# Hybrid state-space and attention layer with product-key expert lookup

A Trainium2 kernel in raw Bass, and a series of changes to it. Each change is traced through the code, then its result is given.

The Sync engine streams weight pieces through a ring of four buffers; the Scalar engine copies each into `w_hi`, the Vector engine forms the remainder `w_lo`, and the Tensor engine multiplies both parts in `products(s)`. One step index s drives the Scalar, Vector and Tensor engines, and each fits side work (convolution, state space, attention, norms) around the pieces through its `beside` functions. Each full-row norm (k = 0 to 3) takes row sums of squares into `stat`, then `mean`, `root` and `inverse`, passed between Scalar and Vector engines by counting semaphores. Near the end the Vector engine picks 16 experts for each of 8 heads, and Pool stages the picks and has the rows gathered into 8 slots. All order between engines comes from semaphore counts that only rise.

## The inputs

The reference program's inputs, by name, type and shape:

~~~text
x: float32 [1, 256, 2048]
p: float32 [1, 1, 256, 256]
positions: int32 [1, 256]
norm1_g: float32 [1, 2048]
w_in: float32 [1, 2048, 15424]
conv_w: float32 [1, 5, 3072]
conv_b: float32 [1, 3072]
a_log_f: float32 [1, 32]
a_log_b: float32 [1, 32]
dt_bias_f: float32 [1, 32]
dt_bias_b: float32 [1, 32]
d_skip: float32 [1, 32]
ssd_norm_g: float32 [1, 2048]
q_norm_g: float32 [1, 64]
k_norm_g: float32 [1, 64]
lam_q1: float32 [1, 64]
lam_k1: float32 [1, 64]
lam_q2: float32 [1, 64]
lam_k2: float32 [1, 64]
subln_g: float32 [1, 128]
w_ssd_br: float32 [1, 2048, 2048]
w_att_br: float32 [1, 2048, 2048]
w_out: float32 [1, 2048, 2048]
norm2_g: float32 [1, 2048]
peer_wq: float32 [1, 2048, 2048]
peer_keys: float32 [1, 8, 2, 128, 128]
peer_u: float32 [1, 16384, 2048]
peer_v: float32 [1, 16384, 2048]
norm3_g: float32 [1, 2048]
ple_gate_w: float32 [1, 2048, 2048]
ple_up_w: float32 [1, 256, 2048]
~~~

## The kernel

This version passes the check below. Parts that the changes do not touch are left out, as marked.

~~~python
from contextlib import ExitStack
import concourse.bass as bass
import numpy as np
from concourse import mybir
F32 = mybir.dt.float32
F32R = mybir.dt.float32r
I32 = mybir.dt.int32
U32 = mybir.dt.uint32
ALU = mybir.AluOpType
ACT = mybir.ActivationFunctionType
AX = mybir.AxisListType
P = 128
D = 2048
TT = 2
S = TT * P
KC = D // P
SSD_HEADS, SSD_DIM, GROUPS, STATE = 32, 64, 4, 128
HPG = SSD_HEADS // GROUPS
CONV_K = 5
XBC = (D + 2 * GROUPS * STATE) // P
ATT_HEADS, ATT_DIM = 16, 64
EXPERT_HEADS, NKEYS, TOPK = 8, 128, 16
PICKS = EXPERT_HEADS * TOPK
PLE = 256
EPS = 1e-6
LAM_INIT = 0.2
SCALE = ATT_DIM ** -0.5
LOWEST = -3.0e38
SLOTS = 8
NB = 512
PIECE = 2 * NB
RING = 4
AHEAD = 2
STAGES = [("xbc", 6), ("q", 4), ("k", 4), ("v", 4), ("z", 4), ("gates", 8),
          ("ssd_out", 4), ("att_out", 4), ("w_out", 4), ("peer_q", 4), ("ple_gate", 4)]
FIRST = {}
# ... lines 37 to 40 left out
BLOCKS = _n
PIECES = 8 * BLOCKS
# ... lines 43 to 46 left out
O_NORM = 219
Y_NORM = 179
X_NORM = 339
KEYS_0 = 350
TURNS = {1: FIRST["ssd_out"], 2: FIRST["att_out"], 3: FIRST["w_out"], 4: FIRST["peer_q"]}
G1, GS, G2, G3, GA, CW = 0, 16, 32, 48, 64, 65
CB = CW + XBC * CONV_K
COLS = CB + XBC
R_DTB, R_ALOG, R_DSKIP, R_QG, R_KG, R_LAM, R_INV = 0, 64, 128, 160, 224, 288, 544
ROWS = 576
class Steps:
    def __init__(self, eng, sem):
        self.eng, self.sem, self.n = eng, sem, 0
    def mark(self, ins):
        ins.then_inc(self.sem, 1)
        self.n = self.n + 1
# ... lines 63 to 72 left out
def build(nc, x, wall, wdt_in, cols, rows, pos, g2, keys_t, peer_u, peer_v, p_t, ple_up, out):
    ctx = ExitStack()
    with ctx:
        def sb(name, shape, dt=F32):
            return ctx.enter_context(nc.sbuf_tensor(name, shape, dt))
        def sem(name):
            return ctx.enter_context(nc.semaphore(name))
# ... lines 80 to 116 left out
        v16, i16, i16f, sc16, ps16, psf, ef, esum, picks, gate, dots = carve(
            0, (KC, TOPK), (KC, TOPK), (KC, TOPK), (EXPERT_HEADS, TOPK), (EXPERT_HEADS, TOPK),
            (2, PICKS), (2, PICKS), (2, EXPERT_HEADS), (TT, PICKS), (TT, PICKS), (TT, PICKS))
        i16, ps16, picks = i16.bitcast(U32), ps16.bitcast(U32), picks.bitcast(I32)
        PS = ctx.enter_context(nc.psum_tensor("PS", [P, 8 * NB], F32))
        def blk(first, n=1):
            return work[:, first * D:(first + n) * D]
        def bank(b, n=1):
            return PS[:, b * NB:(b + n) * NB]
        def tiles(v):
            return v.rearrange("p (t d) -> p t d", t=TT)
        def by_block(v):
            return v.rearrange("p (b t n) -> p b t n", t=TT, n=NB)
        small_in = sem("small_in")
        x_in = [sem(f"x_in{t}") for t in range(TT)]
        masks = sem("masks")
        raw_in = [sem(f"raw_in{k}") for k in range(RING)]
        hi_split = sem("hi_split")
        lo_split = sem("lo_split")
        used = sem("used")
        banks_free = sem("banks_free")
        own_act = sem("own_act")
        own_dve = sem("own_dve")
        own_pool = sem("own_pool")
        squares = sem("squares")
        means = sem("means")
        roots = sem("roots")
        inverses = sem("inverses")
        h_ready = sem("h_ready")
# ... lines 146 to 255 left out
        JUNK = [7, 3, 0, 0]
# ... lines 257 to 268 left out
        def read_out(s, j=1):
            if s % 8 != j or s < 8:
                return None, 0, 0
            n = s // 8 - 1
            name = [m for m, k in STAGES if FIRST[m] <= n][-1]
            return name, n - FIRST[name], n % 2
        block = ctx.enter_context(nc.Block())
        @block.sync
        def _(sp):
            for t in range(TT):
                sp.dma_start(x_sb[:, t, :], x[t]).then_inc(x_in[t], 16)
            for k in range(RING):
                sp.dma_start(w_raw[:, k, :], wall[k]).then_inc(raw_in[k], 16)
            with sp.Fori(1, PIECES // RING) as g:
                for k in range(RING):
                    sp.wait_ge(lo_split, RING * g - RING + k + 1)
                    sp.dma_start(w_raw[:, k, :], wall[bass.ds(RING * g + k, 1)]
                                 .rearrange("o p n -> (o p) n")).then_inc(raw_in[k], 16)
            with sp.Fori(0, D // NB) as b:
                sp.wait_ge(out_ready, b + 1)
                sp.dma_start(out[:, :, bass.ds(b * NB, NB)].rearrange("t p n -> p t n"),
                             x1[:, :, bass.ds(b * NB, NB)]).then_inc(stored, 16)
            sp.wait_ge(stored, 16 * (D // NB))
        @block.gpsimd
        def _(pool):
# ... lines 294 to 343 left out
            for t in range(TT):
                pool.dma_start(x1[:, t, :], x[t]).then_inc(x_again, 16)
            pool.dma_start(g2_sb, g2[0:1, :].to_broadcast([P, D])).then_inc(g2_in, 16)
            pool.dma_start(blk(6), keys_t).then_inc(keys_in, 16)
            pool.wait_ge(h2_ready, 1)
            done = 0
            for t in range(TT):
                for table in (peer_u, peer_v):
                    with pool.Fori(0, PICKS // (2 * SLOTS)) as i:
                        for half in range(2):
                            first = done + half * SLOTS + 2 * SLOTS * i
                            pool.wait_ge(row_free, first + 1)
                            if table is peer_u and half == 0:
                                pool.wait_ge(picked, EXPERT_HEADS * t + i + 1)
                            pool.tensor_copy(staged[:, half * SLOTS:(half + 1) * SLOTS],
                                             picks[:, t, bass.ds(i * 2 * SLOTS + half * SLOTS, SLOTS)])\
                                .then_inc(indices_staged, 1)
                            pool.wait_ge(indices_staged, done // SLOTS + 2 * i + half + 1)
                            for s in range(SLOTS):
                                pool.wait_ge(row_free, first + s + 1)
                                if done == 0 and half == 0 and s == 6:
                                    pool.wait_ge(key_sum, 4)
                                pool.sem_inc(gathers_due, 1)
# ... lines 367 to 372 left out
                    if done == PICKS:
                        pool.wait_ge(picked, TT * EXPERT_HEADS)
                        pool.dma_start(blk(10, 2), ple_up).then_inc(ple_in, 16)
                        pool.dma_start(small[:, 0:2 * S], p_t).then_inc(ple_in, 16)
        @block.scalar
        def _(act):
# ... lines 379 to 384 left out
            def hi(n):
                act.wait_ge(raw_in[n % RING], 16 * (n // RING + 1))
                act.wait_ge(used, n + 1)
                if n == RING - 1:
                    act.wait_ge(dt_sum, 1)
                act.activation(w_hi[:, n % RING, :], w_raw[:, n % RING, :], ACT.Copy).then_inc(hi_split, 1)
            def square(k, t, src):
                if t:
                    act.wait_ge(own_act, k + 1)
                ins = act.activation(bank(0, 4) if (k, t) == (3, 0) else blk(JUNK[k]), src[:, t, :],
                                     ACT.Square, accum_out=stat[:, k, 0, t:t + 1])
                ins.then_inc(squares if t else own_act, 1)
            def root(k):
                act.wait_ge(means, k + 1)
                act.activation(stat[:, k, 2, :], stat[:, k, 1, :], ACT.Sqrt).then_inc(roots, 1)
            def gain(k, c):
                at = GA if k == 2 else {0: G1, 1: GS, 4: G2, 5: G3}[k] + c
                return colc[:, at:at + 1]
            def turn(k, m):
                act.wait_ge(turned, 8 * k + m + 1)
                if k == 3:
                    act.activation(act_hi[:, 2 * m:2 * m + 2, :],
                                   bank(4 + m % 4).rearrange("p (c s) -> p c s", c=2), ACT.Copy)\
                        .then_inc(turned_hi, 1)
                    return
                for c in range(2):
                    ins = act.activation(act_hi[:, 2 * m + c, :], bank(4 + m % 4)[:, c * S:(c + 1) * S],
                                         ACT.Copy, scale=gain(k, 2 * m + c))
                ins.then_inc(turned_hi, 1)
            def xbc_rows(b, parity):
                act.wait_ge(pad_zero, 2)
                for m in range(2):
                    act.activation(pad[:, 4 * parity + 2 * m:4 * parity + 2 * m + 2, 2:2 + S],
                                   bank(2 * parity + m).rearrange("p (m s) -> p m s", m=2),
                                   ACT.Copy).then_inc(banks_free, 1)
            def beside_xbc(s):
                if s == 2:
                    act.wait_ge(dt_abs, 1)
                    act.activation(dtt[:, 1, :], dtt[:, 1, :], ACT.Exp, scale=-1.0).then_inc(dt_exp, 1)
                    act.activation(aexp, rowc[:, R_ALOG:R_ALOG + 64], ACT.Exp).then_inc(dt_exp, 1)
                if s == 10:
                    act.wait_ge(dec_sum, 1)
                    act.activation(ex, bank(4)[:, 0:4 * SSD_HEADS].rearrange("p (k h) -> p k h", k=4),
                                   ACT.Exp).then_inc(dec_exp, 1)
                if s == 18:
                    act.wait_ge(lam_sum, 1)
                    act.activation(lam[:, 0:2], lam[:, 0:2], ACT.Exp).then_inc(lam_exp, 1)
                    act.wait_ge(angles, 1)
                    act.activation(ang[:, 0:2], ang[:, 0:2], ACT.Sin).then_inc(sines, 1)
                if s % 8 == 7 and s > 8:
                    b = s // 8 - 1
                    act.wait_ge(conved, b + 1)
                    act.activation(xbc[:, 4 * b:4 * b + 4, :], conv[:, 4 * (b % 2):4 * (b % 2) + 4, :],
                                   ACT.Silu).then_inc(silued, 1)
            def beside_ssd(s):
                for m in (2 * (s - XT_0 - 1), 2 * (s - XT_0 - 1) + 1):
                    if 0 <= m < 10:
                        act.wait_ge(xt_turned, m + 1)
                        t, q = m % 2, m // 2
                        act.activation(xt[:, t, q * NB:(q + 1) * NB] if q < 4 else bt[:, t, :],
                                       bank(4 + m % 4), ACT.Copy).then_inc(xt_out, 1)
                n, at = ssd_step(s)
                if 0 <= n < 8 and at in (1, 5):
                    r = at // 4
                    act.wait_ge(seg_sum, 2 * n + r + 1)
                    if n:
                        act.wait_ge(y_sum, n)
                    for q in range(2):
                        ins = act.activation(em[:, r, 4 * q:4 * q + 4, :],
                                             bank(4 + q).rearrange("p (h l) -> p h l", h=4), ACT.Exp)
                    ins.then_inc(seg_exp, 1)
                if 0 <= n < 8 and at == 6:
                    act.wait_ge(state_sum, n + 1)
                    act.activation(hs, bank(7), ACT.Copy).then_inc(state_out, 1)
                n, at = norm_step(s)
                if 0 <= n < 16:
                    if at == 0:
                        if n:
                            act.wait_ge(head_ms, n)
                        act.activation(sq, head_src(n), ACT.Square).then_inc(head_sq, 1)
                    if at == 2:
                        act.wait_ge(head_ms, n + 1)
                        act.activation(hstat[:, 2, 0:8], hstat[:, 1, 0:8], ACT.Sqrt).then_inc(head_rt, 1)
            def beside_att(s):
# ... lines 469 to 487 left out
                if 0 <= t < TT and at == 0:
# ... lines 489 to 491 left out
                    act.activation(o_sq.rearrange("p (b n) -> p b n", b=4), qkv[:, 0:4, t, :],
                                   ACT.Square).then_inc(head_sq, 1)
                if 0 <= t < TT and at == 2:
                    act.wait_ge(head_ms, 17 + t)
# ... lines 496 to 501 left out
            def beside(s):
# ... lines 503 to 533 left out
                if s in (X_NORM, X_NORM + 2):
                    act.wait_ge(banks_free, 4 + 2 * FIRST["peer_q"])
                    square(2, (s - X_NORM) // 2, x1)
                if s == X_NORM + 6:
# ... lines 538 to 543 left out
            def key_rows(b):
# ... lines 545 to 547 left out
                if b >= 2:
                    act.wait_ge(picked, 2 * b - 2)
                for t, dst in ((0, scores_0[:, b % 2]), (1, scores_1[:, b])):
                    act.activation(dst, bank(4 + 2 * (b % 2) + t).rearrange("p (n k) -> p n k", n=4),
                                   ACT.Copy, scale=stat[:, 2, 3, t:t + 1]).then_inc(key_out, 1)
            def pq_rows(b, parity):
                if b == 0:
                    act.wait_ge(head_ms, 18)
                if b >= 2:
                    act.wait_ge(key_sum, b - 1)
                for m in range(2):
                    act.activation(pq[:, b % 2, 2 * m:2 * m + 2, :],
                                   bank(2 * parity + m).rearrange("p (m s) -> p m s", m=2), ACT.Copy)\
                        .then_inc(banks_free, 1)
            for n in range(AHEAD):
                hi(n)
            act.wait_ge(x_in[0], 16)
            square(0, 0, x_sb)
            act.wait_ge(small_in, 64)
            act.activation(w_hi[:, RING - 1, :], wdt, ACT.Copy).then_inc(dt_hi, 1)
            root(0)
            for m in range(8):
                turn(0, m)
            for s in range(8 * FIRST["ple_gate"]):
                hi(s + AHEAD)
                beside(s)
            act.wait_ge(used, RING + 8 * FIRST["ple_gate"])
            pq_rows(3, 1)
            key_rows(3)
            def turn5(t):
                for m in range(4):
                    act.wait_ge(turned, 40 + 4 * t + m + 1)
                    for c in range(4):
                        ins = act.activation(act_hi[:, 4 * m + c, t * P:(t + 1) * P],
                                             bank(4 + m)[:, c * P:(c + 1) * P], ACT.Copy,
                                             scale=gain(5, 4 * m + c))
                    ins.then_inc(turned_hi, 1)
            for t in range(TT):
                act.wait_ge(top_sub, (t + 1) * EXPERT_HEADS)
                act.activation(gate[:, t, :], gate[:, t, :], ACT.Exp).then_inc(top_exp, 1)
                act.wait_ge(row_free, SLOTS + (2 * t + 1) * PICKS)
                act.activation(dots[:, t, :], dots[:, t, :], ACT.Gelu).then_inc(gelued, 1)
                if t == 0:
                    for b in range(D // NB):
                        act.wait_ge(ple_sum, b + 1)
                        act.activation(up_sb[:, b], tiles(bank(2 * (b % 2), 2)), ACT.Copy).then_inc(ple_out, 1)
                    act.wait_ge(row_free, SLOTS + 2 * PICKS)
                    turn5(0)
                    act.wait_ge(ple_out, 4)
                    square(3, 0, x1)
            act.wait_ge(row_free, SLOTS + 4 * PICKS)
            turn5(1)
            square(3, 1, x1)
            for s in range(8 * FIRST["ple_gate"], PIECES + 8):
                if s + AHEAD < PIECES:
                    hi(s + AHEAD)
                if s == 8 * FIRST["ple_gate"] + 3:
                    root(3)
                name, b, parity = read_out(s, 1)
                if name == "ple_gate":
                    act.wait_ge(used, RING + 8 * (s // 8))
                    if b == 0:
# ... lines 610 to 612 left out
                    for t in range(TT):
                        act.activation(g_ple[:, parity, t, :], bank(2 * parity + t), ACT.Sigmoid,
                                       scale=stat[:, 3, 3, t:t + 1]).then_inc(banks_free, 1)
        @block.vector
        def _(dve):
            own = Steps(dve, own_dve)
            dve.sem_inc(row_free, SLOTS)
            def step(ins):
                own.mark(ins)
                own.wait()
            def lo(n):
                dve.wait_ge(hi_split, n + 1)
                dve.tensor_tensor(w_lo[:, n % RING, :], w_raw[:, n % RING, :],
                                  w_hi[:, n % RING, :].bitcast(F32), ALU.subtract).then_inc(lo_split, 1)
            def mean(k):
                if k == 0:
                    dve.wait_ge(own_act, 1)
                else:
                    dve.wait_ge(squares, k)
                dve.tensor_scalar(stat[:, k, 1, :], stat[:, k, 0, :], 1.0 / D, EPS, ALU.mult, ALU.add)\
                    .then_inc(means, 1)
            def inverse(k):
                dve.wait_ge(roots, k + 1)
                dve.reciprocal(stat[:, k, 3, :], stat[:, k, 2, :]).then_inc(inverses, 1)
                dve.wait_ge(inverses, k + 1)
            def gain(k, c):
                at = GA if k == 2 else {0: G1, 1: GS, 4: G2, 5: G3}[k] + c
                return colc[:, at:at + 1]
            def turn(k, m):
                dve.wait_ge(turned_hi, 8 * k + m + 1)
                if k == 3:
                    dve.tensor_tensor(act_lo[:, 2 * m:2 * m + 2, :],
                                      bank(4 + m % 4).rearrange("p (c s) -> p c s", c=2),
                                      act_hi[:, 2 * m:2 * m + 2, :].bitcast(F32), ALU.subtract)\
                        .then_inc(turned_lo, 1)
                    return
                for c in range(2):
                    ins = dve.scalar_tensor_tensor(
                        out=act_lo[:, 2 * m + c, :], in0=bank(4 + m % 4)[:, c * S:(c + 1) * S],
                        scalar=gain(k, 2 * m + c), in1=act_hi[:, 2 * m + c, :].bitcast(F32),
                        op0=ALU.mult, op1=ALU.subtract)
                ins.then_inc(turned_lo, 1)
            def dt_before():
                dve.wait_ge(dt_sum, 1)
                step(dve.tensor_tensor(dtt[:, 0, :].rearrange("p (t h) -> p t h", t=TT),
                                       bank(4)[:, 0:TT * 64].rearrange("p (t h) -> p t h", t=TT),
                                       rowc[:, R_DTB:R_DTB + 64].unsqueeze(1).to_broadcast([P, TT, 64]),
                                       ALU.add))
                dve.scalar_tensor_tensor(out=dtt[:, 1, :], in0=dtt[:, 0, :], scalar=-1.0, in1=dtt[:, 0, :],
                                         op0=ALU.mult, op1=ALU.max).then_inc(dt_abs, 1)
            def dt_and_a():
                dve.wait_ge(dt_exp, 2)
                s_, s2, p_ = dtt[:, 2, :], dtt[:, 3, :], dtt[:, 4, :]
                step(dve.tensor_scalar(s2, dtt[:, 1, :], 2.0, None, ALU.add))
                step(dve.reciprocal(p_, s2))
                step(dve.tensor_tensor(s_, dtt[:, 1, :], p_, ALU.mult))
                step(dve.tensor_tensor(s2, s_, s_, ALU.mult))
                step(dve.tensor_scalar(p_, s2, 1.0 / 17, None, ALU.mult))
                for k in range(7, 0, -1):
                    step(dve.scalar_tensor_tensor(out=p_, in0=p_, scalar=1.0 / (2 * k + 1), in1=s2,
                                                  op0=ALU.add, op1=ALU.mult))
                step(dve.scalar_tensor_tensor(out=p_, in0=p_, scalar=1.0, in1=s_, op0=ALU.add, op1=ALU.mult))
                step(dve.tensor_scalar(s2, dtt[:, 0, :], 0.0, None, ALU.max))
                step(dve.scalar_tensor_tensor(out=dtv.rearrange("p t h -> p (t h)"), in0=p_, scalar=2.0,
                                              in1=s2, op0=ALU.mult, op1=ALU.add))
                for t in range(TT):
                    ins = dve.scalar_tensor_tensor(out=av[:, t, :], in0=dtv[:, t, :], scalar=-1.0,
                                                   in1=aexp, op0=ALU.mult, op1=ALU.mult)
                ins.then_inc(a_ready, 1)
            def rotary_angles(k):
                C1, C2 = 6.28125, 0.0019350051879882812
                C3 = 6.283185307179586 - C1 - C2
                MAGIC, PI = 1.5 * 2.0 ** 23, 3.1415925
# ... lines 686 to 723 left out
            def conv_chunk(b, m):
# ... lines 725 to 728 left out
                for tap in range(CONV_K):
                    w = colc[:, CW + CONV_K * ch + tap:CW + CONV_K * ch + tap + 1]
                    if tap == 0:
                        ins = dve.tensor_scalar(conv[:, k, :], pad[:, k, 0:S], w,
                                                colc[:, CB + ch:CB + ch + 1], ALU.mult, ALU.add)
                    else:
                        own.wait()
                        ins = dve.scalar_tensor_tensor(out=conv[:, k, :], in0=pad[:, k, tap:tap + S],
                                                       scalar=w, in1=conv[:, k, :],
                                                       op0=ALU.mult, op1=ALU.add)
                    if tap == CONV_K - 1 and m == 3:
                        ins.then_inc(conved, 1)
                    else:
                        own.mark(ins)
            def beside_xbc(s):
                if s == 1:
                    dt_before()
                if s == 3:
                    dt_and_a()
                if s == 8:
                    rotary_angles(0)
                if s == 9:
                    lambda_sums()
                if s == 10:
                    rotary_angles(1)
                if s == 15:
                    dve.wait_ge(dec_exp, 1)
                    for t in range(TT):
                        ins = dve.tensor_tensor(dd[:, t, :], dtv[:, t, 32 * t:32 * t + 32], ex[:, 2 + t, :],
                                                ALU.mult)
                    ins.then_inc(decayed, 1)
                if s == 24:
                    trigonometry()
                if s > 8 and 3 <= s % 8 <= 6:
                    conv_chunk(s // 8 - 1, s % 8 - 3)
# ... lines 764 to 802 left out
            def beside_ssd(s):
                n, at = ssd_step(s)
                if 1 <= n < 9 and at == 0:
                    outputs(n - 1)
                if 0 <= n < 8:
                    if at == 3:
                        dve.wait_ge(cb_sum, n + 1)
                        if n:
                            dve.wait_ge(em_ready, 2 * n)
                        for r, m in ((0, upper), (1, lower)):
                            ins = dve.tensor_tensor(cbm[:, r, :], bank(7)[:, 0:P], m[:, :], ALU.mult)
                        ins.then_inc(cb_out, 1)
                        dve.wait_ge(cb_out, n + 1)
                    if at == 4:
                        decayed_cb(n, 0)
                    if at == 7:
                        decayed_cb(n, 1)
                n, at = norm_step(s)
                if 0 <= n < 16:
                    if at == 1:
                        head_norm(n)
                    if at == 3:
                        rope(n)
# ... lines 826 to 889 left out
            def beside(s):
# ... lines 891 to 897 left out
                if name == "z":
                    dve.wait_ge(banks_free, 4 + 2 * (FIRST["z"] + b + 1))
                    y = xt[:, :, b * NB:(b + 1) * NB]
                    dve.tensor_tensor(y, y, z_tmp[:, parity], ALU.mult).then_inc(y_gated, 1)
# ... lines 902 to 910 left out
                if name == "att_out":
                    for t in range(TT):
                        dve.tensor_tensor(g_att[:, b, t, :], g_att[:, b, t, :], out_banks[t], ALU.mult)\
                            .then_inc(banks_free, 1)
                    dve.wait_ge(banks_free, 4 + 2 * (FIRST["att_out"] + b + 1))
                    dve.tensor_tensor(mixed[:, b], mixed[:, b], g_att[:, b], ALU.add).then_inc(mixed_ready, 1)
                if name == "w_out":
# ... lines 918 to 942 left out
            def top16(rows):
                for r in range(2):
# ... lines 945 to 951 left out
                    if r == 0:
                        for src, vals, idx in rows:
                            own.mark(dve.match_replace(src, vals[:, 0:8], src, LOWEST))
                        own.wait()
            def best_keys(t, h):
                dve.wait_ge(key_out, 2 * (h // 2) + t + 1)
                src = (scores_0[:, (h // 2) % 2], scores_1[:, h // 2])[t]
                top16([(src[:, 2 * (h % 2) + k, :], v16[:, 2 * h + k, :], i16[:, 2 * h + k, :])
                       for k in range(2)])
            def best_sums(t, h):
                a0, a1 = v16[:, 2 * h, :], v16[:, 2 * h + 1, :]
                step(dve.tensor_tensor(cand.rearrange("p (a b) -> p a b", a=TOPK),
                                       a0.unsqueeze(2).to_broadcast([P, TOPK, TOPK]),
                                       a1.unsqueeze(1).to_broadcast([P, TOPK, TOPK]), ALU.add))
                top16([(cand, sc16[:, h, :], ps16[:, h, :])])
                dve.tensor_scalar(gate[:, t, h * TOPK:(h + 1) * TOPK], sc16[:, h, :], sc16[:, h, 0:1], None,
                                  ALU.subtract).then_inc(top_sub, 1)
            def experts(t, h):
                n = 2 * TOPK
                at = slice(h * TOPK, h * TOPK + n)
                pk = picks[:, t, at]
                pos16 = ps16.rearrange("p h k -> p (h k)")[:, at].bitcast(I32)
                step(dve.tensor_copy(i16f[:, 2 * h:2 * h + 4, :], i16[:, 2 * h:2 * h + 4, :]))
                for k in range(2):
                    if k == 0:
                        step(dve.tensor_scalar(pk, pos16, 4, None, ALU.logical_shift_right))
                    else:
                        step(dve.tensor_scalar(pk, pos16, TOPK - 1, None, ALU.bitwise_and))
                    step(dve.tensor_copy(psf[:, k, at], pk))
                    step(dve.tensor_tensor(onehot, psf[:, k, at].unsqueeze(2).to_broadcast([P, n, TOPK]),
                                           iota_f[:, :].unsqueeze(1).to_broadcast([P, n, TOPK]), ALU.is_equal))
                    oh = onehot.rearrange("p (h k) c -> p h k c", h=2)
                    ii = i16f.rearrange("p (h k) c -> p h k c", k=2)[:, h:h + 2, k, :]
                    step(dve.tensor_tensor(oh, oh, ii.unsqueeze(2).to_broadcast([P, 2, TOPK, TOPK]), ALU.mult))
                    step(dve.tensor_reduce(ef[:, k, at], onehot, AX.X, ALU.add))
                step(dve.scalar_tensor_tensor(out=psf[:, 0, at], in0=ef[:, 0, at], scalar=float(NKEYS),
                                              in1=ef[:, 1, at], op0=ALU.mult, op1=ALU.add))
                dve.tensor_copy(pk, psf[:, 0, at]).then_inc(picked, 2)
            def softmax(t):
                dve.wait_ge(top_exp, t + 1)
                g3 = gate[:, t, :].rearrange("p (h k) -> p h k", h=EXPERT_HEADS)
                step(dve.tensor_reduce(esum[:, 0, :], g3, AX.X, ALU.add))
                step(dve.reciprocal(esum[:, 1, :], esum[:, 0, :]))
                step(dve.tensor_tensor(g3, g3, esum[:, 1, :].unsqueeze(2).to_broadcast([P, EXPERT_HEADS, TOPK]),
                                       ALU.mult))
            def key_steps(b, at):
                if at in (1, 3):
                    best_keys(0, 2 * b + at // 2)
                if at in (2, 4):
                    best_sums(0, 2 * b + at // 2 - 1)
                if at == 5:
                    experts(0, 2 * b)
            def between_rows(n):
                rest = [(b, at) for b in range(4) for at in range(1, 6)
                        if KEYS_0 + 8 * b + at >= 8 * FIRST["ple_gate"]]
                if n < len(rest):
                    key_steps(*rest[n])
                    return
                h, at = 2 * ((n - len(rest)) // 5), (n - len(rest)) % 5
                if h >= EXPERT_HEADS:
                    return
                if at in (0, 2):
                    best_keys(1, h + at // 2)
                if at in (1, 3):
                    best_sums(1, h + at // 2)
                if at == 4:
                    experts(1, h)
            for b in range(2):
                dve.memset(pad[:, 4 * b:4 * b + 4, :], 0.0).then_inc(pad_zero, 1)
            for n in range(AHEAD):
                lo(n)
            dve.wait_ge(dt_hi, 1)
            dve.tensor_tensor(w_lo[:, RING - 1, :], wdt, w_hi[:, RING - 1, :].bitcast(F32), ALU.subtract)\
                .then_inc(dt_lo, 1)
            dve.wait_ge(x_in[1], 16)
            step(dve.scalar_tensor_tensor(out=blk(6), in0=x_sb[:, 1, :], scalar=1.0, in1=x_sb[:, 1, :],
                                          op0=ALU.mult, op1=ALU.mult, accum_out=stat[:, 0, 0, 1:2]))
            mean(0)
            inverse(0)
            for t in range(TT):
                ins = dve.tensor_scalar(x_sb[:, t, :], x_sb[:, t, :], stat[:, 0, 3, t:t + 1], None, ALU.mult)
            ins.then_inc(h_ready, 1)
            dve.wait_ge(small_in, 64)
            for m in range(8):
                turn(0, m)
            for s in range(8 * FIRST["ple_gate"]):
                lo(s + AHEAD)
                beside(s)
            def turn5(t):
                for m in range(4):
                    dve.wait_ge(turned_hi, 40 + 4 * t + m + 1)
                    for c in range(4):
                        ins = dve.scalar_tensor_tensor(
                            out=act_lo[:, 4 * m + c, t * P:(t + 1) * P], in0=bank(4 + m)[:, c * P:(c + 1) * P],
                            scalar=gain(5, 4 * m + c),
                            in1=act_hi[:, 4 * m + c, t * P:(t + 1) * P].bitcast(F32),
                            op0=ALU.mult, op1=ALU.subtract)
                    ins.then_inc(turned_lo, 1)
            rows_used = 0
            for t in range(TT):
                def dot(i, s, at):
                    dve.wait_ge(row_in[s], 16 * (rows_used // SLOTS) + 16 * i + 16)
                    dve.scalar_tensor_tensor(out=slot[:, s, :], in0=slot[:, s, :], scalar=1.0,
                                             in1=h2[:, t, :], op0=ALU.mult, op1=ALU.mult,
                                             accum_out=dots[:, t, at]).then_inc(row_free, 1)
                if t == 0:
                    for i in range(PICKS // SLOTS):
                        for s in range(SLOTS):
                            dot(i, s, slice(i * SLOTS + s, i * SLOTS + s + 1))
                            if s % 4 == 1:
                                between_rows(2 * i + s // 4)
                else:
                    with dve.Fori(0, PICKS // SLOTS) as i:
                        for s in range(SLOTS):
                            dot(i, s, bass.ds(i * SLOTS + s, 1))
                rows_used += PICKS
                softmax(t)
                dve.wait_ge(gelued, t + 1)
                step(dve.tensor_tensor(dots[:, t, :], dots[:, t, :], gate[:, t, :], ALU.mult))
                with dve.Fori(0, PICKS // SLOTS) as i:
                    for s in range(SLOTS):
                        dve.wait_ge(row_free, SLOTS + rows_used + SLOTS * i + s)
                        dve.wait_ge(row_in[s], 16 * (rows_used // SLOTS) + 16 * i + 16)
                        dve.scalar_tensor_tensor(out=x1[:, t, :], in0=slot[:, s, :],
                                                 scalar=dots[:, t, bass.ds(i * SLOTS + s, 1)],
                                                 in1=x1[:, t, :], op0=ALU.mult, op1=ALU.add)\
                            .then_inc(row_free, 1)
                rows_used += PICKS
                turn5(t)
            for s in range(8 * FIRST["ple_gate"], PIECES + 8):
                if s + AHEAD < PIECES:
                    lo(s + AHEAD)
                if s == 8 * FIRST["ple_gate"] + 2:
                    mean(3)
                if s == 8 * FIRST["ple_gate"] + 5:
                    inverse(3)
                name, b, parity = read_out(s, 2)
                if name == "ple_gate":
                    dve.wait_ge(banks_free, 4 + 2 * (s // 8))
                    dve.wait_ge(ple_out, b + 1)
                    step(dve.tensor_tensor(g_ple[:, parity], g_ple[:, parity], up_sb[:, b], ALU.mult))
                    xs = x1[:, :, b * NB:(b + 1) * NB]
                    dve.tensor_tensor(xs, xs, g_ple[:, parity], ALU.add).then_inc(out_ready, 1)
        @block.tensor
        def _(pe):
            def mm(out_, lhs, rhs, start, stop, shared=False):
                return nc.tensor.matmul(out_, lhs, rhs, start=start, stop=stop, skip_group_check=shared)
            def source(k, t, c):
                if k == 0:
                    return x_sb[:, t, c * P:(c + 1) * P]
                if k == 1:
                    return xt[:, t, c * P:(c + 1) * P]
# ... lines 1104 to 1107 left out
                return x1[:, t, c * P:(c + 1) * P]
            def turn(k, m):
                if k == 0 and m == 0:
                    pe.wait_ge(h_ready, 1)
                if k == 1 and m == 0:
                    pe.wait_ge(y_gated, 4)
                    pe.wait_ge(o_done, ATT_HEADS)
                if k == 2 and m == 0:
                    pe.wait_ge(o_ready, 2)
                if k == 3:
                    pe.wait_ge(mixed_ready, m // 2 + 1)
                if k == 4:
                    pe.wait_ge(banks_free, 4 + 2 * (FIRST["w_out"] + m // 2 + 1))
                if 8 * k + m >= 4:
                    pe.wait_ge(turned_lo, 8 * k + m - 3)
                for c in range(2):
                    for t in range(TT):
                        ins = pe.transpose(bank(4 + m % 4)[:, c * S + t * P:c * S + (t + 1) * P],
                                           source(k, t, 2 * m + c), ident[:, :])
                ins.then_inc(turned, 1)
            def products(s):
                b, j = s // 8, s % 8
                name = [m for m, k in STAGES if FIRST[m] <= b][-1]
                if j == 0:
                    pe.wait_ge(banks_free, 2 * b + 2)
                for k, first in TURNS.items():
                    if b == first:
                        pe.wait_ge(turned_lo, 8 * k + j + 1)
                if b == 0:
                    pe.wait_ge(turned_lo, j + 1)
                if name == "ple_gate" and b == FIRST[name]:
                    pe.wait_ge(turned_lo, 44 + j // 2 + 1)
                pe.wait_ge(lo_split, s + 1)
                for cc in range(2):
                    c = 2 * j + cc
                    wh = w_hi[:, s % RING, cc * NB:(cc + 1) * NB]
                    wl = w_lo[:, s % RING, cc * NB:(cc + 1) * NB]
                    if name in ("xbc", "peer_q"):
                        for m in range(4):
                            o = bank(2 * (b % 2) + m // 2)[:, (m % 2) * S:(m % 2 + 1) * S]
                            cut = slice(m * P, (m + 1) * P)
                            mm(o, wh[:, cut], act_hi[:, c, :], c == 0 and m % 2 == 0, False, True)
                            mm(o, wh[:, cut], act_lo[:, c, :], False, False, True)
                            ins = mm(o, wl[:, cut], act_hi[:, c, :], False, c == KC - 1, True)
                    else:
                        for t in range(TT):
                            o, cut = bank(2 * (b % 2) + t), slice(t * P, (t + 1) * P)
                            mm(o, act_hi[:, c, cut], wh, c == 0, False)
                            mm(o, act_hi[:, c, cut], wl, False, False)
                            ins = mm(o, act_lo[:, c, cut], wh, False, c == KC - 1)
                ins.then_inc(used, 1)
            def dt_products():
                pe.wait_ge(turned_lo, 8)
                pe.wait_ge(dt_lo, 1)
                for t in range(TT):
                    for c in range(KC):
                        o = bank(4)[:, t * 64:(t + 1) * 64]
                        cut, w = slice(t * P, (t + 1) * P), slice(c * 64, (c + 1) * 64)
                        mm(o, act_hi[:, c, cut], w_hi[:, RING - 1, w], c == 0, False)
                        mm(o, act_hi[:, c, cut], w_lo[:, RING - 1, w], False, False)
                        ins = mm(o, act_lo[:, c, cut], w_hi[:, RING - 1, w], False, c == KC - 1)
                ins.then_inc(dt_sum, 1)
# ... lines 1170 to 1265 left out
            def beside_att(s):
# ... lines 1267 to 1275 left out
                if 1 <= h < 17 and at == 3:
                    times_v(h - 1)
                if 0 <= h < 14 and at == 3:
                    turn_qk(h + 2)
            def key_products(b):
                pe.wait_ge(keys_in, 16)
                pe.wait_ge(banks_free, 4 + 2 * (FIRST["peer_q"] + b + 1))
                if b == 0:
                    pe.wait_ge(turned_lo, 40)
                if b >= 2:
                    pe.wait_ge(key_out, 2 * b - 2)
                for t in range(TT):
                    for n in range(4):
                        ins = mm(bank(4 + 2 * (b % 2) + t)[:, n * NKEYS:(n + 1) * NKEYS],
                                 pq[:, b % 2, n, t * P:(t + 1) * P], keys_sb[:, 4 * b + n, :], True, True)
                ins.then_inc(key_sum, 1)
            pe.wait_ge(masks, 6)
            for m in range(4):
                turn(0, m)
            for s in range(8 * FIRST["ple_gate"]):
                products(s)
                if s < 2:
                    turn(0, 4 + 2 * s)
                    turn(0, 5 + 2 * s)
                if s == 1:
                    dt_products()
                if s < ATT_0 - 3:
                    beside_ssd(s)
                else:
                    beside_att(s)
                due = turn_step(s, 0)
                if due:
                    turn(*due)
                name, b, parity = read_out(s, 3)
                if name == "peer_q":
# ... lines 1311 to 1314 left out
            for b in range(D // NB):
                if b >= 2:
                    pe.wait_ge(ple_out, b - 1)
                for t in range(TT):
                    for c in range(2):
# ... lines 1320 to 1322 left out
            for t in range(TT):
                pe.wait_ge(row_free, SLOTS + 2 * (t + 1) * PICKS)
                for m in range(4):
                    if t:
                        pe.wait_ge(turned_lo, 40 + m + 1)
                    for c in range(4):
                        ins = pe.transpose(bank(4 + m)[:, c * P:(c + 1) * P], source(5, t, 4 * m + c),
                                           ident[:, :])
                    ins.then_inc(turned, 1)
            pe.wait_ge(ple_out, 4)
            for s in range(8 * FIRST["ple_gate"], PIECES):
                products(s)
def _columns(m, nblocks):
    return m.reshape(8, 2, P, nblocks, NB).transpose(3, 0, 2, 1, 4).reshape(nblocks * 8, P, PIECE)
def kernel(**inputs):
# ... lines 1338 to 1377 left out
    args = [nc.dram_tensor(n, v.shape, mybir.dt.from_np(v.dtype), kind="ExternalInput").ap()
            for n, v in arrays.items()]
    out = nc.dram_tensor("out", (TT, P, D), F32, kind="ExternalOutput").ap()
# ... lines 1381 to 1384 left out
~~~

## The check

Each version is built for the chip and then run in the instruction-level simulator with its race detector on. The run must end, and the outputs must be finite and agree with the reference within bounds. A version can fail by a data race (a PSUM bank conflict among them), a semaphore race, a deadlock, NaN or inf, wrong values, a read of memory that it has not written, or a refusal by the build. The simulator fills memory that was never written with NaN and refuses most reads of bytes that still belong to an earlier tile.

## Change 1, to the kernel above

~~~diff
--- before.py
+++ after.py
@@ -1023,9 +1023,6 @@
             dve.wait_ge(dt_hi, 1)
             dve.tensor_tensor(w_lo[:, RING - 1, :], wdt, w_hi[:, RING - 1, :].bitcast(F32), ALU.subtract)\
                 .then_inc(dt_lo, 1)
-            dve.wait_ge(x_in[1], 16)
-            step(dve.scalar_tensor_tensor(out=blk(6), in0=x_sb[:, 1, :], scalar=1.0, in1=x_sb[:, 1, :],
-                                          op0=ALU.mult, op1=ALU.mult, accum_out=stat[:, 0, 0, 1:2]))
             mean(0)
             inverse(0)
             for t in range(TT):
~~~

The change removes the Vector engine's wait on x_in[1] and the instruction that squares x_sb[:, 1, :] and sums it into stat[:, 0, 0, 1:2]. Two things are to be checked: whether stat[:, 0, 0, 1:2] is written before mean(0) reads it, and whether x_sb[:, 1, :] is known to have landed before the Vector engine scales it in place.

`mean(0)` reads `stat[:, k, 0, :]`, which is columns 0 and 1 because TT = 2. Its only wait is `dve.wait_ge(own_act, 1)`, met by `square(0, 0, x_sb)`, whose `accum_out=stat[:, k, 0, t:t + 1]` fills column 0. Column 1 was filled by the deleted instruction through `accum_out=stat[:, 0, 0, 1:2]`. The Scalar engine goes from `square(0, 0, x_sb)` to `root(0)`, which waits on means, so whatever it does later stands behind `mean(0)`. Column 1 of `stat` is unwritten when `mean(0)` reads it.

Sync loads the two halves of `x_sb` under separate semaphores. The Scalar engine's start waits on `x_in[0]`, and the deleted line was the Vector engine's wait on `x_in[1]`. The in-place scaling at t = 1 then has no wait on `x_in[1]` behind it.

The fault in `stat` is met before that scaling: `mean(0)` and `inverse(0)` precede the scaling loop on the in-order Vector queue. Column 1's unwritten bytes would spoil the second half's scale.

Verdict: it reads memory that it has not written, or goes out of bounds.

Result: the version read memory that it had not written, or went out of bounds.

~~~text
RuntimeError: Attempt to read data for sbuf tensor stat (id: 20) accessed memory that's partially uninitialized
~~~

## Change 2, to the kernel above

This one passes the check and is taken as given; a later change starts from it.

~~~diff
--- before.py
+++ after.py
@@ -128,7 +128,7 @@
         def by_block(v):
             return v.rearrange("p (b t n) -> p b t n", t=TT, n=NB)
         small_in = sem("small_in")
-        x_in = [sem(f"x_in{t}") for t in range(TT)]
+        x_in = sem("x_in")
         masks = sem("masks")
         raw_in = [sem(f"raw_in{k}") for k in range(RING)]
         hi_split = sem("hi_split")
@@ -276,7 +276,7 @@
         @block.sync
         def _(sp):
             for t in range(TT):
-                sp.dma_start(x_sb[:, t, :], x[t]).then_inc(x_in[t], 16)
+                sp.dma_start(x_sb[:, t, :], x[t]).then_inc(x_in, 16)
             for k in range(RING):
                 sp.dma_start(w_raw[:, k, :], wall[k]).then_inc(raw_in[k], 16)
             with sp.Fori(1, PIECES // RING) as g:
@@ -391,8 +391,7 @@
             def square(k, t, src):
                 if t:
                     act.wait_ge(own_act, k + 1)
-                ins = act.activation(bank(0, 4) if (k, t) == (3, 0) else blk(JUNK[k]), src[:, t, :],
-                                     ACT.Square, accum_out=stat[:, k, 0, t:t + 1])
+                ins = act.activation(blk(JUNK[k]), src[:, t, :], ACT.Square, accum_out=stat[:, k, 0, t:t + 1])
                 ins.then_inc(squares if t else own_act, 1)
             def root(k):
                 act.wait_ge(means, k + 1)
@@ -418,7 +417,7 @@
                                    bank(2 * parity + m).rearrange("p (m s) -> p m s", m=2),
                                    ACT.Copy).then_inc(banks_free, 1)
             def beside_xbc(s):
-                if s == 2:
+                if s == 1:
                     act.wait_ge(dt_abs, 1)
                     act.activation(dtt[:, 1, :], dtt[:, 1, :], ACT.Exp, scale=-1.0).then_inc(dt_exp, 1)
                     act.activation(aexp, rowc[:, R_ALOG:R_ALOG + 64], ACT.Exp).then_inc(dt_exp, 1)
@@ -561,8 +560,9 @@
                         .then_inc(banks_free, 1)
             for n in range(AHEAD):
                 hi(n)
-            act.wait_ge(x_in[0], 16)
-            square(0, 0, x_sb)
+            for t in range(TT):
+                act.wait_ge(x_in, 32)
+                square(0, t, x_sb)
             act.wait_ge(small_in, 64)
             act.activation(w_hi[:, RING - 1, :], wdt, ACT.Copy).then_inc(dt_hi, 1)
             root(0)
@@ -593,10 +593,9 @@
                         act.activation(up_sb[:, b], tiles(bank(2 * (b % 2), 2)), ACT.Copy).then_inc(ple_out, 1)
                     act.wait_ge(row_free, SLOTS + 2 * PICKS)
                     turn5(0)
-                    act.wait_ge(ple_out, 4)
-                    square(3, 0, x1)
             act.wait_ge(row_free, SLOTS + 4 * PICKS)
             turn5(1)
+            square(3, 0, x1)
             square(3, 1, x1)
             for s in range(8 * FIRST["ple_gate"], PIECES + 8):
                 if s + AHEAD < PIECES:
@@ -741,7 +740,7 @@
                     else:
                         own.mark(ins)
             def beside_xbc(s):
-                if s == 1:
+                if s == 0:
                     dt_before()
                 if s == 3:
                     dt_and_a()
@@ -1001,21 +1000,9 @@
                     best_sums(0, 2 * b + at // 2 - 1)
                 if at == 5:
                     experts(0, 2 * b)
-            def between_rows(n):
-                rest = [(b, at) for b in range(4) for at in range(1, 6)
-                        if KEYS_0 + 8 * b + at >= 8 * FIRST["ple_gate"]]
-                if n < len(rest):
-                    key_steps(*rest[n])
-                    return
-                h, at = 2 * ((n - len(rest)) // 5), (n - len(rest)) % 5
-                if h >= EXPERT_HEADS:
-                    return
-                if at in (0, 2):
-                    best_keys(1, h + at // 2)
-                if at in (1, 3):
-                    best_sums(1, h + at // 2)
-                if at == 4:
-                    experts(1, h)
+            def key_rest():
+                for s in range(8 * FIRST["ple_gate"], KEYS_0 + 32):
+                    key_steps((s - KEYS_0) // 8, (s - KEYS_0) % 8)
             for b in range(2):
                 dve.memset(pad[:, 4 * b:4 * b + 4, :], 0.0).then_inc(pad_zero, 1)
             for n in range(AHEAD):
@@ -1023,9 +1010,6 @@
             dve.wait_ge(dt_hi, 1)
             dve.tensor_tensor(w_lo[:, RING - 1, :], wdt, w_hi[:, RING - 1, :].bitcast(F32), ALU.subtract)\
                 .then_inc(dt_lo, 1)
-            dve.wait_ge(x_in[1], 16)
-            step(dve.scalar_tensor_tensor(out=blk(6), in0=x_sb[:, 1, :], scalar=1.0, in1=x_sb[:, 1, :],
-                                          op0=ALU.mult, op1=ALU.mult, accum_out=stat[:, 0, 0, 1:2]))
             mean(0)
             inverse(0)
             for t in range(TT):
@@ -1037,6 +1021,7 @@
             for s in range(8 * FIRST["ple_gate"]):
                 lo(s + AHEAD)
                 beside(s)
+            key_rest()
             def turn5(t):
                 for m in range(4):
                     dve.wait_ge(turned_hi, 40 + 4 * t + m + 1)
@@ -1058,8 +1043,12 @@
                     for i in range(PICKS // SLOTS):
                         for s in range(SLOTS):
                             dot(i, s, slice(i * SLOTS + s, i * SLOTS + s + 1))
-                            if s % 4 == 1:
-                                between_rows(2 * i + s // 4)
+                            if s == 1 and i % 2 == 0:
+                                best_keys(1, i // 2)
+                            if s == 1 and i % 2 == 1:
+                                best_sums(1, i // 2)
+                            if s == 5 and i % 4 == 3:
+                                experts(1, i // 2 - 1)
                 else:
                     with dve.Fori(0, PICKS // SLOTS) as i:
                         for s in range(SLOTS):
@@ -1133,8 +1122,6 @@
                 for k, first in TURNS.items():
                     if b == first:
                         pe.wait_ge(turned_lo, 8 * k + j + 1)
-                if b == 0:
-                    pe.wait_ge(turned_lo, j + 1)
                 if name == "ple_gate" and b == FIRST[name]:
                     pe.wait_ge(turned_lo, 44 + j // 2 + 1)
                 pe.wait_ge(lo_split, s + 1)
@@ -1290,15 +1277,11 @@
                                  pq[:, b % 2, n, t * P:(t + 1) * P], keys_sb[:, 4 * b + n, :], True, True)
                 ins.then_inc(key_sum, 1)
             pe.wait_ge(masks, 6)
-            for m in range(4):
+            for m in range(8):
                 turn(0, m)
+            dt_products()
             for s in range(8 * FIRST["ple_gate"]):
                 products(s)
-                if s < 2:
-                    turn(0, 4 + 2 * s)
-                    turn(0, 5 + 2 * s)
-                if s == 1:
-                    dt_products()
                 if s < ATT_0 - 3:
                     beside_ssd(s)
                 else:
~~~

## Change 3, on top of change 2

~~~diff
--- before.py
+++ after.py
@@ -350,6 +350,8 @@
             for t in range(TT):
                 for table in (peer_u, peer_v):
                     with pool.Fori(0, PICKS // (2 * SLOTS)) as i:
+                        if table is peer_u:
+                            pool.wait_ge(picked, EXPERT_HEADS * t + i + 1)
                         for half in range(2):
                             first = done + half * SLOTS + 2 * SLOTS * i
                             pool.wait_ge(row_free, first + 1)
@@ -624,10 +626,7 @@
                 dve.tensor_tensor(w_lo[:, n % RING, :], w_raw[:, n % RING, :],
                                   w_hi[:, n % RING, :].bitcast(F32), ALU.subtract).then_inc(lo_split, 1)
             def mean(k):
-                if k == 0:
-                    dve.wait_ge(own_act, 1)
-                else:
-                    dve.wait_ge(squares, k)
+                dve.wait_ge(squares, k + 1)
                 dve.tensor_scalar(stat[:, k, 1, :], stat[:, k, 0, :], 1.0 / D, EPS, ALU.mult, ALU.add)\
                     .then_inc(means, 1)
             def inverse(k):
~~~

The change makes mean(k) wait on squares for k + 1 at every k and adds a Pool wait on picked at the top of each peer_u iteration. Two things are to be checked: whether squares reaches k + 1 exactly when both sums for k are in stat, and whether the picked count awaited is reached without needing rows that Pool has yet to gather.

`square(k, 0, src)` increments own_act. `square(k, 1, src)` waits `act.wait_ge(own_act, k + 1)` and increments squares. At k = 0 the version it starts from calls both after `act.wait_ge(x_in, 32)` and before `root(0)`, so squares becomes 1 with both columns of `stat[:, 0, 0, :]` written. The kernel's own waits asked squares for k at k = 1, 2 and 3, one increment each; with the k = 0 increment in front, they become the second, third and fourth. The count k + 1 marks both sums of k.

Iteration i of 8 asks picked for `EXPERT_HEADS * t + i + 1`, the same count as the line under `half == 0`. Each `experts` call adds 2. For t = 0 the last call, `experts(0, 6)`, is `key_steps(3, 5)` inside `key_rest()`, ahead of every `dot`, so counts 1 to 8 need no row. For t = 1 the calls stand in the first dot loop at i = 3, 7, 11 and 15, the last after dot 126 of 128. Pool first asks for more than 8 under `if done == PICKS:`, where it asks for 16 after issuing the 128 peer_u rows of t = 0; those dots need no other rows, so no circle forms.

Verdict: it passes the check.

Result: the version passed the check.

## Change 4, on top of change 3

~~~diff
--- before.py
+++ after.py
@@ -350,8 +350,6 @@
             for t in range(TT):
                 for table in (peer_u, peer_v):
                     with pool.Fori(0, PICKS // (2 * SLOTS)) as i:
-                        if table is peer_u:
-                            pool.wait_ge(picked, EXPERT_HEADS * t + i + 1)
                         for half in range(2):
                             first = done + half * SLOTS + 2 * SLOTS * i
                             pool.wait_ge(row_free, first + 1)
~~~

The change removes the Pool wait on picked that stands at the top of each peer_u iteration, before the loop over half. Two things are to be checked: whether the wait on picked under half == 0 comes before every read of that iteration's picks, and whether one such wait covers the picks that both halves copy into staged.

At half 0 of a peer_u iteration Pool meets `pool.wait_ge(row_free, first + 1)`, then `pool.wait_ge(picked, EXPERT_HEADS * t + i + 1)`, then the `pool.tensor_copy` into `staged`. The deleted wait asked the same count, and only the row_free wait, which reads no picks, stood between the two. Every copy of half 0 therefore still follows picked at 8 * t + i + 1. No increment goes away, so no wait loses its supply.

The two halves copy columns 16 * i to 16 * i + 7 and 16 * i + 8 to 16 * i + 15 of `picks[:, t, :]`. TOPK is 16, so both belong to head i. `experts(t, h)` fills 32 columns, heads h and h + 1, and its increment of 2 sits on the final `dve.tensor_copy(pk, psf[:, 0, at])`; the earlier scratch writes to `pk` do not raise picked. For i = 2, t = 0 the wait asks 3 and passes when the count goes from 2 to 4, with heads 2 and 3 complete. Half 1 follows on Pool's strict FIFO queue, and peer_v follows i = 7, which asked for all eight heads.

Verdict: it passes the check.

Result: the version passed the check.

## Change 5, to the kernel above

~~~diff
--- before.py
+++ after.py
@@ -625,10 +625,7 @@
                 dve.tensor_tensor(w_lo[:, n % RING, :], w_raw[:, n % RING, :],
                                   w_hi[:, n % RING, :].bitcast(F32), ALU.subtract).then_inc(lo_split, 1)
             def mean(k):
-                if k == 0:
-                    dve.wait_ge(own_act, 1)
-                else:
-                    dve.wait_ge(squares, k)
+                dve.wait_ge(squares, k + 1)
                 dve.tensor_scalar(stat[:, k, 1, :], stat[:, k, 0, :], 1.0 / D, EPS, ALU.mult, ALU.add)\
                     .then_inc(means, 1)
             def inverse(k):
~~~

The change replaces the two-way wait in mean(k), own_act for k == 0 and squares for k otherwise, with a wait on squares for k + 1. Two things are to be checked: whether squares receives an increment for k = 0 that lets mean(0) proceed, and whether for each later k the count k + 1 is reached once both sums are in stat.

`ins.then_inc(squares if t else own_act, 1)` gives squares an increment only from a call with t = 1. At k = 0 the Scalar engine calls `square(0, 0, x_sb)` alone, which raises own_act. The other sum, `stat[:, 0, 0, 1:2]`, is made by the Vector engine under `step`, which marks own_dve. Thus k = 0 adds nothing to squares, yet `mean(0)` now waits for squares to reach 1.

The circle closes in the start code. The Vector engine stops in `mean(0)`, so means stays 0. The Scalar engine, after `square(0, 0, x_sb)` and the dt_hi copy, enters `root(0)` and stops at `act.wait_ge(means, k + 1)` with k = 0. Every later `square` call lies behind `root(0)` on that engine, so squares stays 0. h_ready is never raised either, and the Tensor engine stops in `turn(0, 0)`.

For k = 1 to 3 the awaited count rises from k to k + 1 while no `square(k, 1)` call is added, so those waits are one too high as well. They are never met, because k = 0 stops first.

Verdict: it deadlocks.

Result: the version deadlocked.

~~~text
DeadlockException: Deadlock detected!
simulate(): machine quiescent with 53 timeline(s) still parked — deadlock:
  core 0 I-13477: parked on SemWait { wait: SyncWait { sync_type: semaphore, id: 109, ant_name: Some("lo_split"), wait_mode: sem_ge_reg, wait_value: None, wait_reg: Some("SP_tmp_83") }, receive_overhead_ns: 0 }
  core 0 I-144: parked on SemWait { wait: SyncWait { sync_type: semaphore, id: 133, ant_name: Some("xt_out"), wait_mode: sem_ge_imm, wait_value: Some(10), wait_reg: None }, receive_overhead_ns: 8 }
  core 0 I-2692: parked on SemWait { wait: SyncWait { sync_type: semaphore, id: 115, ant_name: Some("squares"), wait_mode: sem_ge_imm, wait_value: Some(1), wait_reg: None }, receive_overhead_ns: 7 }
[cut]
~~~

## Change 6, on top of change 3

~~~diff
--- before.py
+++ after.py
@@ -350,8 +350,6 @@
             for t in range(TT):
                 for table in (peer_u, peer_v):
                     with pool.Fori(0, PICKS // (2 * SLOTS)) as i:
-                        if table is peer_u:
-                            pool.wait_ge(picked, EXPERT_HEADS * t + i + 1)
                         for half in range(2):
                             first = done + half * SLOTS + 2 * SLOTS * i
                             pool.wait_ge(row_free, first + 1)
@@ -1121,6 +1119,8 @@
                 for k, first in TURNS.items():
                     if b == first:
                         pe.wait_ge(turned_lo, 8 * k + j + 1)
+                if b == 0:
+                    pe.wait_ge(turned_lo, j + 1)
                 if name == "ple_gate" and b == FIRST[name]:
                     pe.wait_ge(turned_lo, 44 + j // 2 + 1)
                 pe.wait_ge(lo_split, s + 1)
@@ -1276,11 +1276,15 @@
                                  pq[:, b % 2, n, t * P:(t + 1) * P], keys_sb[:, 4 * b + n, :], True, True)
                 ins.then_inc(key_sum, 1)
             pe.wait_ge(masks, 6)
-            for m in range(8):
+            for m in range(4):
                 turn(0, m)
-            dt_products()
             for s in range(8 * FIRST["ple_gate"]):
                 products(s)
+                if s < 2:
+                    turn(0, 4 + 2 * s)
+                    turn(0, 5 + 2 * s)
+                if s == 1:
+                    dt_products()
                 if s < ATT_0 - 3:
                     beside_ssd(s)
                 else:
~~~

The change drops the outer Pool wait on picked, and interleaves turn(0, 4) to turn(0, 7) and dt_products with the first two products calls, adding a turned_lo wait. Two things are to be checked: whether dt_before at s == 0 can wait on dt_sum without blocking what the Tensor engine needs first, and whether each products call in block 0 follows its act_hi and act_lo chunks.

The Vector engine does `lo(0)`, `lo(1)`, the dt_lo subtraction and eight `turn(0, m)` before its step loop; `dt_before()` at s == 0 then waits on dt_sum. Toward dt_sum the Tensor engine runs turns 0 to 3, `products(0)`, turns 4 and 5, `products(1)`, turns 6 and 7, `dt_products()`. These ask lo_split for 1 and 2, turned_lo for at most 4, then `dt_products()` asks turned_lo for 8 and dt_lo for 1. All come from before that loop, and turn 7 precedes the wait for 8. `lo(3)` already stood behind dt_sum, since `hi(3)` waits on it at n == RING - 1. No circle forms.

`products(j)` in block 0 reads chunks 2j and 2j + 1. The Vector `turn(0, j)` waits turned_hi for j + 1, so the Scalar chunks stand, and raises turned_lo on the second of its two in-order writes. The added wait asks exactly j + 1; from s = 2 on, `dt_products()` has already asked 8.

For Pool, the line under `half == 0` still asks the same picked count ahead of the copy.

Verdict: it passes the check.

Result: the version passed the check.
